# A change to a kernel

A Trainium2 kernel in Tile. Each change is traced through the code before it is run; then its result is given, and at the end why.

## The inputs

From the reference program:

~~~python
D_MODEL = 1024
BATCH = 1
SEQ = 512
DEPTH = 1
D_MIX = D_MODEL
D_NSA = D_MIX // 2
D_CONV = D_MIX - D_NSA
HEAD_DIM = 64
N_HEADS = D_NSA // HEAD_DIM
N_KV = 2
REP = N_HEADS // N_KV
KV_W = N_KV * HEAD_DIM
N_GATES = 3 * N_HEADS
D_IN = D_NSA + 6 * KV_W + N_GATES + 3 * D_CONV
L_CMP = 32
S_CMP = 16
L_SLC = 64
N_SEL = 16
WINDOW = 512
Q_BLOCK = 128
CMP_HIDDEN = 256
CONV_W = 3
D_FF = 2816
N_BUCKETS = 32
MAX_DIST = 128
RMS_EPS = 1e-6
NEG = -1e30
FORCE_BONUS = 1e4
kernel_name = "hybrid_nsa_shortconv_convffn_block"
_drawn_inputs = setup_inputs
def setup_inputs(seed: int = 0) -> dict:
    key = jax.random.key(seed)
    ks = jax.random.split(key, 20)
    def nrm(k, shape, scale):
        return jax.random.normal(k, shape, jnp.float32) * scale
    return {
        'x': nrm(ks[0], (BATCH, SEQ, D_MODEL), 1.0),
        'norm_mix_pre': 1.0 + nrm(ks[1], (DEPTH, D_MODEL), 0.05),
        'norm_mix_post': 1.0 + nrm(ks[2], (DEPTH, D_MODEL), 0.05),
        'norm_ffn_pre': 1.0 + nrm(ks[3], (DEPTH, D_MODEL), 0.05),
        'norm_ffn_post': 1.0 + nrm(ks[4], (DEPTH, D_MODEL), 0.05),
        'w_in': nrm(ks[5], (DEPTH, D_MODEL, D_IN), D_MODEL ** -0.5),
        'pe_cmp_k': nrm(ks[6], (DEPTH, L_CMP, HEAD_DIM), 0.5),
        'pe_cmp_v': nrm(ks[7], (DEPTH, L_CMP, HEAD_DIM), 0.5),
        'w_cmp_k1': nrm(ks[8], (DEPTH, L_CMP * HEAD_DIM, CMP_HIDDEN), (L_CMP * HEAD_DIM) ** -0.5),
        'w_cmp_k2': nrm(ks[9], (DEPTH, CMP_HIDDEN, HEAD_DIM), CMP_HIDDEN ** -0.5),
        'w_cmp_v1': nrm(ks[10], (DEPTH, L_CMP * HEAD_DIM, CMP_HIDDEN), (L_CMP * HEAD_DIM) ** -0.5),
        'w_cmp_v2': nrm(ks[11], (DEPTH, CMP_HIDDEN, HEAD_DIM), CMP_HIDDEN ** -0.5),
        'rel_bias': nrm(ks[12], (N_HEADS, N_BUCKETS), 0.5),
        'conv_mix_w': nrm(ks[13], (DEPTH, CONV_W, D_CONV), CONV_W ** -0.5),
        'w_out': nrm(ks[14], (DEPTH, D_MIX, D_MODEL), D_MIX ** -0.5),
        'w_ffn_up': nrm(ks[15], (DEPTH, D_MODEL, 2 * D_FF), D_MODEL ** -0.5),
        'ffn_conv_w': nrm(ks[16], (DEPTH, CONV_W, 2 * D_FF), CONV_W ** -0.5),
        'w_ffn_down': nrm(ks[17], (DEPTH, D_FF, D_MODEL), D_FF ** -0.5),
    }
def setup_inputs(seed=0):
    import zlib
    import numpy as np
    out = dict(_drawn_inputs(seed))
    spreads = {}
    factors = {'pe_cmp_k': 3.597}
    for name, (base, spread) in spreads.items():
        noise = np.random.default_rng([zlib.crc32(name.encode()), seed]).standard_normal(out[name].shape)
        drawn = base * np.exp(spread * noise) if base else spread * noise
        out[name] = jnp.asarray(drawn.astype(out[name].dtype))
    for name, factor in factors.items():
        out[name] = (out[name] * factor).astype(out[name].dtype)
    return out
~~~

## The kernel

This version passes the check below.

~~~python
import math
from contextlib import ExitStack, nullcontext
import numpy as np
import concourse.bass as bass
import concourse.tile as tile
from concourse import mybir
from concourse._compat import with_exitstack
from concourse.masks import make_identity
F32 = mybir.dt.float32
F32R = mybir.dt.float32r
AF = mybir.ActivationFunctionType
ALU = mybir.AluOpType
AX = mybir.AxisListType
S = 512
D = 1024
P = 128
NT = S // P
KT = D // P
HD = 64
NH = 8
NG = 2
NB = 32
NCMP = 31
DFF = 2816
NF = DFF // P
EPS = 1e-6
BIG = 1e30
ORDER = ("c1 q2:4 h0 q2:4 h1 q3:4 h2 q3:4 h3 g0:4 h4 g0:4 h5 x0:4 h6 x0:4 h7 s b0 "
         "g1 x1 b1 g2 x2 b2 g3 x3 b3")
LOADS = "T0 g w T1 T2 w b T3 T4 T5 w T6 T7 w", "x0 x1 v x2 x3 w"
T_TILES = 20
WARM = 8
def f32(ap):
    return ap.bitcast(F32)
class Stream:
    def __init__(self, tc, nc, raw, ring, items, loads=3, splits=2):
        self.tc, self.nc, self.raw, self.ring, self.items = tc, nc, raw, ring, items
        self.loads, self.splits = loads, splits
        self.raws, self.tiles = [], []
        self.at = 0
        self.early = False
        self.pool_lo = set()
        self.pieces = {}
        self.other = {}
    def _load(self):
        n = len(self.raws)
        src, cols, name = self.items[n][:3]
        t = self.raw.tile([P, 1024], F32, tag="raw", name=f"raw_{name}")
        self.nc.sync.dma_start(t[:, :cols], src)
        self.raws.append(t)
    def _split(self):
        n = len(self.tiles)
        _, cols, name = self.items[n][:3]
        pool, tag, bufs = self.other.get(name, (self.ring, "ring", None))
        t = pool.tile([P, 2, 1024], F32R, tag=tag, bufs=bufs, name=f"w_{name}")
        eng = self.nc.gpsimd if name in self.pool_lo else self.nc.vector
        step = self.pieces.get(name, cols)
        for c in range(0, cols, step):
            cs = slice(c, c + step)
            self.nc.scalar.activation(t[:, 0, cs], self.raws[n][:, cs], AF.Copy)
            eng.tensor_tensor(t[:, 1, cs], self.raws[n][:, cs], f32(t[:, 0, cs]), op=ALU.subtract)
        self.tiles.append(t)
    def ahead(self, splits, loads):
        last = len(self.items)
        while len(self.tiles) < min(self.at + splits, last):
            while len(self.raws) <= len(self.tiles):
                self._load()
            with self.tc.high_priority(30) if self.early else nullcontext():
                self._split()
        while len(self.raws) < min(self.at + loads, last):
            self._load()
    def next(self, ahead=None):
        ahead = self.splits if ahead is None else ahead
        self.ahead(1, 1)
        t = self.tiles[self.at]
        self.at += 1
        self.ahead(ahead, ahead + self.loads)
        return t
@with_exitstack
def block_kernel(ctx: ExitStack, tc: tile.TileContext, a, out):
    nc = tc.nc
    MM = nc.tensor.matmul
    act = nc.scalar.activation
    const = ctx.enter_context(tc.tile_pool(name="const", bufs=1))
    rawp = ctx.enter_context(tc.tile_pool(name="rawp", bufs=3))
    ringp = ctx.enter_context(tc.tile_pool(name="ringp", bufs=4))
    hpool = ctx.enter_context(tc.tile_pool(name="hpool", bufs=1))
    ps = ctx.enter_context(tc.tile_pool(name="ps", bufs=1, space=bass.MemoryType.PSUM))
    dram = ctx.enter_context(tc.tile_pool(name="dram", bufs=1, space=bass.MemoryType.DRAM))
    def bank(tag, bufs, name):
        return ps.tile([P, 512], F32, tag=tag, bufs=bufs, name=name)
    mm_bank = lambda name: bank("mm", 3, name)
    sc_bank = lambda name: bank("sc", 2, name)
    pt_bank = lambda name: bank("pt", 2, name)
    o_bank = lambda name: bank("o", 1, name)
    def split(hi, lo, src):
        act(hi, src, AF.Copy)
        nc.vector.tensor_tensor(lo, src, f32(hi), op=ALU.subtract)
    VK = [0, 2, 5, KT]
    items = [(a["w_v"][:, 280 * VK[n]:280 * VK[n + 1]], 280 * (VK[n + 1] - VK[n]), f"v{n}") for n in range(3)]
    wt = lambda n, name: (a["w_t"][n].rearrange("p k c -> p (k c)"), 1024, name)
    c1 = lambda c: (a["w_c1"][c].rearrange("p l c -> p (l c)"), 1024, f"c1_{c}")
    items += [wt(2, "k0"), wt(3, "k1"), wt(0, "c0"), wt(4, "q0"), wt(5, "q1"), wt(1, "c1")]
    named = {"q2": wt(6, "q2"), "q3": wt(7, "q3")}
    named.update({f"h{c}": c1(c) for c in range(8)})
    named.update({f"{n}{c}": wt(8 + 3 * c + k, f"t{n}{c}") for c in range(4) for k, n in enumerate("gxb")})
    steps = {"s": 1, "q2": 8, "q3": 8, "c1": 8}
    steps.update({f"h{c}": 2 for c in range(8)})
    steps.update({f"{n}{c}": 8 for c in range(4) for n in "gxb"})
    order = []
    for what in ORDER.split():
        name, _, count = what.partition(":")
        order.append((name, int(count) if count else steps[name]))
    assert {n for n, _ in order} == set(steps) and all(sum(c for n, c in order if n == k) == v for k, v in steps.items())
    done_by = lambda names: max(sum(c for _, c in order[:n + 1]) for n, (k, _) in enumerate(order) if k in names)
    PRE1, PRE2, TOTAL = done_by(["q2", "q3", "c1"]), done_by(["s"]), sum(steps.values())
    seen = {"c1"}
    for name, _ in order:
        if name not in seen and name in named:
            items.append(named[name])
            seen.add(name)
    OK = [4, 5, 6, 7, 0, 1, 2, 3]
    items += [(a["w_o"][k * P:(k + 1) * P, :], 1024, f"o{k}") for k in OK]
    UP = [m + h * NF for m in range(NF) for h in range(2)]
    items += [(a["w_u"][m].rearrange("p k c -> p (k c)"), 1024, f"u{m}") for m in UP]
    items += [(a["w_d"][f * P:(f + 1) * P, :], 1024, f"d{f}") for f in range(NF)]
    W = Stream(tc, nc, rawp, ringp, items, loads=0)
    W.pieces["v0"] = 280
    W.pool_lo |= {f"c1_{c}" for c in range(8)}
    def mm3(dst, wh, wl, xh, xl, first, last):
        MM(dst, wh, xh, start=first, stop=False)
        MM(dst, wh, xl, start=False, stop=False)
        MM(dst, wl, xh, start=False, stop=last)
    opool_cm = tc.tile_pool(name="opool", bufs=2)
    opool = opool_cm.__enter__()
    ph1_cm = tc.tile_pool(name="ph1", bufs=1)
    ph1 = ph1_cm.__enter__()
    def r16(name, dt=F32):
        return ph1.tile([P, 4096], dt, tag="r16", bufs=3, name=name)
    def t2(name):
        return ph1.tile([P, 520], F32, tag="t2", bufs=3, name=name)
    startup = tc.manual_schedule()
    startup.__enter__()
    first = const.tile([P, 1], F32, name="first")
    nc.vector.memset(first, 0.0)
    act(first, first, AF.Exp)
    gT = const.tile([P, KT], F32, name="gT")
    xT = r16("xT").rearrange("p (k s) -> p k s", k=KT)
    xt = r16("xt").rearrange("p (t d) -> p t d", t=NT)
    oh = t2("oh")
    relT = const.tile([NB, NH], F32, name="relT")
    zero = ph1.tile([P, S], F32R, tag="pth", bufs=2, name="zero")
    nc.vector.memset(f32(zero), 0.0)
    wu = mm_bank("wu")
    for n in range(WARM):
        MM(wu, zero[:, :P], zero, start=n == 0, stop=n == WARM - 1)
    vec = t2("vec")
    vbig = ph1.tile([NH, P], F32, tag="gz", bufs=1, name="vbig")
    nc.gpsimd.memset(vbig, BIG)
    vd = dram.tile([NH, 640], F32, name="vd")
    def load(what):
        if what == "w":
            W.ahead(0, len(W.raws) + 1)
        elif what == "g":
            nc.sync.dma_start(gT, a["g_mix_pre"])
        elif what == "b":
            nc.sync.dma_start(oh[:NB, :S], a["onehot"])
            nc.sync.dma_start(relT, a["relT"])
        elif what == "v":
            nc.sync.dma_start(vd[:, P - 1:P - 1 + S], vec[:NH, :S])
            nc.sync.dma_start(vd[:, :P - 1], vbig[:, :P - 1])
        elif what[0] == "T":
            k = int(what[1])
            nc.sync.dma_start(xT[:, k, :], a["xT"][k * P:(k + 1) * P, :])
        else:
            t = int(what[1])
            nc.sync.dma_start(xt[:, t, :], a["x"][t * P:(t + 1) * P, :])
    for what in LOADS[0].split():
        load(what)
    mhalf = const.tile([P, 1], F32, name="mhalf")
    nc.gpsimd.memset(mhalf, -0.5)
    ident = const.tile([P, P], F32, name="ident")
    make_identity(nc, ident)
    zc = [ph1.tile([P, NH, 32], F32, name=f"zc{n}") for n in range(2)]
    bd = ph1.tile([P, 2, 4, P], F32R, name="bd")
    for z in zc:
        nc.gpsimd.memset(z, 0.0)
    nc.gpsimd.memset(f32(bd), 0.0)
    G = const.tile([P, NT, 24], F32, name="G")
    KC = const.tile([P, 2, NG, 32], F32R, name="KC")
    VC = const.tile([P, NG, 2, HD], F32R, name="VC")
    def rstd_of(ss, name):
        r = const.tile([P, 1], F32, tag="rstd", bufs=4, name=name)
        nc.gpsimd.tensor_scalar(r, ss[:, 0:1], ss[:, 1:2], EPS, op0=ALU.add, op1=ALU.add)
        nc.gpsimd.tensor_tensor(r, r, mhalf, op=ALU.pow)
        return r
    def stat(name):
        return const.tile([P, 2], F32, tag="stat", bufs=8, name=name)
    hT = hpool.tile([P, 2, KT, S], F32R, name="hT", tag="hT")
    def transposed(dst, t, src, name):
        for q in range(2):
            tr = pt_bank(f"tr_{name}_{t}_{q}")
            for k in range(4):
                nc.tensor.transpose(tr[:, k * P:(k + 1) * P],
                                    src[:, (4 * q + k) * P:(4 * q + k + 1) * P], ident)
            ks, tok = slice(4 * q, 4 * q + 4), slice(t * P, (t + 1) * P)
            split(dst[:, 0, ks, tok], dst[:, 1, ks, tok], tr.rearrange("p (k c) -> p k c", k=4))
    V2 = ph1.tile([P, NT, 2, NG, 2, HD], F32R, name="V2")
    R = const.tile([P, 2, NT], F32, name="R")
    Rb = ph1.tile([P, S], F32, name="Rb")
    ones = ph1.tile([P, P], F32, tag="ptl", bufs=2, name="ones")
    nc.gpsimd.memset(ones, 1.0)
    pvs = [o_bank("pv0"), sc_bank("pv1"), sc_bank("pv2"), pt_bank("pv3")]
    wv = []
    for k in range(KT):
        act(hT[:, 0, k, :], xT[:, k, :], AF.Copy, scale=gT[:, k:k + 1])
        nc.vector.scalar_tensor_tensor(hT[:, 1, k, :], xT[:, k, :], gT[:, k:k + 1], f32(hT[:, 0, k, :]),
                                       op0=ALU.mult, op1=ALU.subtract)
        if k == 1:
            pb = mm_bank("pb")
            MM(pb[:NH, :], relT, oh[:NB, :S], start=True, stop=True)
        if k == 3:
            act(vec[:NH, :S], pb[:NH, :], AF.Copy, scale=-1.0)
            for what in LOADS[1].split():
                load(what)
        if k == 6:
            W.ahead(1, 1)
        if k in VK:
            wv.append(W.next(0))
        w, kk = wv[-1], k - VK[len(wv) - 1]
        mv = w[:, :, kk * 280:kk * 280 + 280]
        for t in range(NT):
            pv, tok = pvs[t][:, :280], slice(t * P, (t + 1) * P)
            MM(pv, hT[:, 0, k, tok], mv[:, 0], start=k == 0, stop=False)
            MM(pv, hT[:, 1, k, tok], mv[:, 0], start=False, stop=False)
            MM(pv, hT[:, 0, k, tok], mv[:, 1], start=False, stop=k == KT - 1)
    dgs = ph1.tile([P, S], F32, tag="pth", bufs=2, name="dgs")
    def square1(t):
        ss = stat(f"ss_{t}")
        act(xt[:, t, :], xt[:, t, :], AF.Square, scale=1.0 / 32.0, accum_out=ss[:, 0:1])
        nc.gpsimd.tensor_scalar(ss[:, 0:1], ss[:, 0:1], 1.0, EPS, op0=ALU.mult, op1=ALU.add)
        nc.gpsimd.tensor_tensor(R[:, 0, t:t + 1], ss[:, 0:1], mhalf, op=ALU.pow)
        nc.vector.tensor_scalar(dgs[:, t * P:(t + 1) * P], ident, R[:, 0, t:t + 1], None, op0=ALU.mult)
    def proj_steps(p, w, k0=0, k1=KT):
        for k in range(k0, k1):
            c = slice(k * P, (k + 1) * P)
            mm3(p, w[:, 0, c], w[:, 1, c], hT[:, 0, k, :], hT[:, 1, k, :], k == 0, k == KT - 1)
            yield
    def proj(name, ahead=None):
        p = mm_bank(f"pp_{name}")
        for _ in proj_steps(p, W.next(ahead)):
            pass
        return p
    for t in range(NT):
        square1(t)
    W.ahead(3, 4)
    pk = [proj("k0", 0), mm_bank("pp_k1")]
    wq = W.next(0)
    for _ in proj_steps(pk[1], wq, 0, 3):
        pass
    prb = mm_bank("prb")
    MM(prb, ones, dgs, start=True, stop=True)
    act(Rb, prb, AF.Copy)
    for _ in proj_steps(pk[1], wq, 3, KT):
        pass
    pc0 = pt_bank("pp_c0")
    W.loads = 3
    wq = W.next(0)
    W.ahead(1, 2)
    for _ in proj_steps(pc0, wq):
        pass
    nc.vector.tensor_scalar(R[:, 1], R[:, 0], -1.0, None, op0=ALU.mult)
    UR = r16("UR").rearrange("p (h u) -> p h u", h=NH)
    for n in range(2):
        nc.sync.dma_start(UR[:, 4 * n:4 * n + 4, :], bass.AP(tensor=vd.tensor, offset=vd.offset + n * 4 * 640,
                                                             ap=[[1, P], [640, 4], [1, S]]))
    def bias(h, u, n, step=1):
        v = UR[:, h, S - 1 - u]
        return bass.AP(tensor=v.tensor, offset=v.offset, ap=[*v.ap, [-step, n]])
    def v_out(t):
        pv = pvs[t]
        r = R[:, 0, t:t + 1]
        src = pv[:, :256].rearrange("p (b d) -> p b d", d=HD)
        v2 = V2[:, t].rearrange("p b g s d -> p (b g) s d")
        act(v2[:, :, 0, :], src, AF.Copy, scale=r)
        nc.vector.scalar_tensor_tensor(v2[:, :, 1, :], src, r, f32(v2[:, :, 0, :]), op0=ALU.mult, op1=ALU.subtract)
        e = const.tile([P, 24], F32, tag="ge", bufs=2, name=f"ge_{t}")
        act(e, pv[:, 256:280], AF.Exp, scale=R[:, 1, t:t + 1])
        nc.vector.tensor_scalar(e, e, 1.0, None, op0=ALU.add)
        nc.vector.reciprocal(G[:, t, :], e)
    startup.__exit__(None, None, None)
    convw = const.tile([P, 4, 3], F32, name="convw")
    ffnw = const.tile([P, 2 * NF, 3], F32, name="ffnw")
    peT = const.tile([P, 2, 16], F32, name="peT")
    nc.sync.dma_start(peT, a["pe"])
    nc.sync.dma_start(convw, a["conv_w"])
    nc.sync.dma_start(ffnw, a["ffn_w"])
    rmask = const.tile([P, 1], F32, name="rmask")
    nc.gpsimd.memset(rmask, 1.0)
    nc.gpsimd.memset(rmask[:NCMP], 0.0)
    def normed(p, name):
        t = t2(name)[:, :S]
        nc.vector.tensor_tensor(t, p, Rb, op=ALU.mult)
        return t
    KK = r16("KK", F32R).rearrange("p (g s j b c) -> p g s j b c", g=NG, s=2, j=NT, b=2)
    for b in range(2):
        t = normed(pk[b], f"kt{b}")
        for g in range(NG):
            own = slice(g * HD, (g + 1) * HD)
            oth = slice((1 - g) * HD, (2 - g) * HD)
            src = t[own, :].rearrange("p (j c) -> p j c", j=NT)
            split(KK[own, g, 0, :, b, :], KK[own, g, 1, :, b, :], src)
            nc.sync.dma_start(f32(KK[oth, g, :, :, b, :]), f32(KK[own, g, :, :, b, :]))
    for t in range(NT):
        v_out(t)
    Q2 = r16("Q2", F32R).rearrange("p (h t) -> p h t", h=NH)
    def queries(qa, p):
        p = normed(p, f"qt{qa}")
        for e in range(2):
            own = slice(e * HD, (e + 1) * HD)
            oth = slice((1 - e) * HD, (2 - e) * HD)
            h = 2 * qa + e
            act(Q2[own, h, :], p[own, :], AF.Copy, scale=-0.125)
            nc.vector.scalar_tensor_tensor(Q2[oth, h, :], p[own, :], -0.125, f32(Q2[own, h, :]),
                                           op0=ALU.mult, op1=ALU.subtract)
    X = opool.tile([P, 16, 2, 2, NG, 32], F32R, tag="o16", name="X")
    nc.vector.memset(f32(X[:, :, :, :, :, NCMP:]), 0.0)
    def blocks(kv, p):
        p = normed(p, f"ct{kv}")
        for lh in range(2):
            x32 = ph1.tile([P, 8, NG, 32], F32, tag="t2", bufs=3, name=f"x32_{kv}_{lh}")
            for lp in range(2):
                for g in range(NG):
                    src = p[g * HD:(g + 1) * HD, :]
                    v = bass.AP(tensor=src.tensor, offset=src.offset + lp + 16 * lh,
                                ap=[src.ap[0], [2, 8], [16, NCMP]])
                    pev = peT[lp * HD:(lp + 1) * HD, kv, lh * 8:lh * 8 + 8]
                    nc.vector.tensor_tensor(
                        x32[lp * HD:(lp + 1) * HD, :, g, :NCMP], v,
                        pev[:, :, None].to_broadcast([HD, 8, NCMP]), op=ALU.add)
            ls = slice(lh * 8, lh * 8 + 8)
            split(X[:, ls, kv, 0, :, :NCMP], X[:, ls, kv, 1, :, :NCMP], x32[:, :, :, :NCMP])
    blocks(0, pc0)
    for qa in range(2):
        queries(qa, proj(f"q{qa}"))
    phs = {}
    def hidden_steps(c):
        if c == 0:
            phs[0] = mm_bank("ph")
        w = W.next()
        for l in range(2):
            l2 = 2 * c + l
            for kv in range(2):
                xs = X[:, l2, kv].rearrange("p s g n -> p (s g n)")
                for s in range(2):
                    cc = slice(l * 512 + kv * 256, l * 512 + kv * 256 + 256)
                    MM(phs[0][:, kv * 256:kv * 256 + 256], xs, w[:, s, cc],
                       start=l2 == 0 and kv == 0 and s == 0, stop=l2 == 15 and kv == 1 and s == 1)
            yield
    def second_layer():
        w2 = ph1.tile([P, 2, 2, HD], F32, tag="gz", bufs=1, name="w2")
        nc.sync.dma_start(w2, a["w_c2"])
        ph = phs[0]
        g1 = t2("g1")
        act(g1[:HD, :S], ph[HD:, :], AF.Copy)
        nc.vector.tensor_tensor(g1[:HD, :S], ph[:HD, :], g1[:HD, :S], op=ALU.add)
        act(g1[:HD, :S], g1[:HD, :S], AF.Gelu_apprx_tanh)
        pg = pt_bank("pg")
        for n in range(4):
            nc.tensor.transpose(pg[:, n * HD:(n + 1) * HD], g1[:HD, n * P:(n + 1) * P], ident[:HD, :HD])
        GT = ph1.tile([P, 2, HD], F32, tag="t2", bufs=3, name="GT")
        GV = ph1.tile([P, 2, NG, 4, 32], F32, tag="t2", bufs=3, name="GV")
        pgv = pg[:, :256].rearrange("p (v f c) -> p v f c", v=2, f=2)
        nc.vector.tensor_copy(GT, pgv[:, 0])
        for g in range(NG):
            nc.vector.tensor_copy(GV[:, :, g], pgv[:, 1, :, None, 32 * g:32 * g + 32].to_broadcast([P, 2, 4, 32]))
        pc = pt_bank("pc")
        for hf in range(2):
            MM(pc[:HD, :HD], w2[:, hf, 0, :], GT[:, hf, :], start=hf == 0, stop=hf == 1)
        split(KC[:HD, 0], KC[:HD, 1], pc[:HD, :HD].rearrange("p (g n) -> p g n", g=NG))
        nc.sync.dma_start(f32(KC[HD:]), f32(KC[:HD]))
        for g in range(NG):
            pvc = pt_bank(f"pvc{g}")
            for hf in range(2):
                MM(pvc[:, :HD], GV[:, hf, g].rearrange("p r n -> p (r n)"), w2[:, hf, 1, :],
                   start=hf == 0, stop=hf == 1)
            split(VC[:, g, 0, :], VC[:, g, 1, :], pvc[:, :HD])
    def c1_steps():
        p = mm_bank("pp_c1")
        yield from proj_steps(p, W.next())
        blocks(1, p)
    def q_steps(qa):
        p = mm_bank(f"pp_q{qa}")
        yield from proj_steps(p, W.next())
        queries(qa, p)
    def s_steps():
        second_layer()
        yield
    oTc = opool.tile([P, 2, 4, S], F32R, tag="o16", name="oTc")
    oTn = opool.tile([P, 2, 4, S], F32R, tag="o16", name="oTn")
    cz, ct = {}, {}
    def g_steps(c):
        p = mm_bank(f"pcg{c}")
        yield from proj_steps(p, W.next())
        z = cz[c] = t2(f"cz{c}")
        nc.vector.tensor_tensor(z[:, 2:S + 2], p, Rb, op=ALU.mult)
        nc.gpsimd.memset(z[:, :2], 0.0)
    def x_steps(c):
        p = mm_bank(f"pxt{c}")
        yield from proj_steps(p, W.next())
        z = cz[c]
        nc.vector.tensor_tensor(z[:, 2:S + 2], p, z[:, 2:S + 2], op=ALU.mult)
        nc.gpsimd.tensor_tensor(z[:, 2:S + 2], z[:, 2:S + 2], Rb, op=ALU.mult)
        t = ct[c] = t2(f"ct{c}")[:, :S]
        nc.gpsimd.tensor_scalar(t, z[:, 2:S + 2], convw[:, c, 2:3], 1.0, op0=ALU.mult, op1=ALU.mult)
        for tap in (1, 0):
            nc.vector.scalar_tensor_tensor(t, z[:, tap:S + tap], convw[:, c, tap:tap + 1], t,
                                           op0=ALU.mult, op1=ALU.add)
        nc.gpsimd.tensor_tensor(t, t, Rb, op=ALU.mult)
    def b_steps(c):
        p = mm_bank(f"pbg{c}")
        yield from proj_steps(p, W.next())
        nc.vector.tensor_tensor(ct[c], p, ct[c], op=ALU.mult)
        split(oTc[:, 0, c, :], oTc[:, 1, c, :], ct[c])
    kinds = {"q": q_steps, "h": hidden_steps, "g": g_steps, "x": x_steps, "b": b_steps}
    def work():
        live = {}
        for name, count in order:
            if name not in live:
                live[name] = (c1_steps() if name == "c1" else s_steps() if name == "s"
                              else kinds[name[0]](int(name[1:])))
            left[name] = left.get(name, steps[name]) - count
            for _ in range(count):
                next(live[name])
                yield
            if not left[name]:
                next(live[name], None)
    left = {}
    filler = work()
    def fill(n):
        for _ in range(n):
            next(filler, None)
    zs, pcs = {}, {}
    def compressed_scores(i):
        pcs[i] = sc_bank(f"pcs{i}")
        pcv = pcs[i].rearrange("p (h s n) -> p h s n", h=NH, s=2)
        for h in range(NH):
            MM(pcv[:, h], Q2[:, h, i * P:(i + 1) * P], KC[:, :, h // 4, :],
               start=True, stop=True)
    def compressed_softmax(i):
        nv = 8 * i + 7
        z = zs[i] = zc[i % 2]
        if i < 2:
            nc.gpsimd.memset(z[:, :, nv:], 0.0)
        pcv = pcs[i].rearrange("p (h s n) -> p h s n", h=NH, s=2)
        zv = z[:, :, :nv]
        u0 = 384 - P * i + 31
        uv = bias(slice(None), u0, nv, 16)
        nc.vector.tensor_tensor(zv, pcv[:, :, 0, :nv], uv, op=ALU.add)
        nc.vector.tensor_tensor(zv, pcv[:, :, 1, :nv], zv, op=ALU.add)
        m = const.tile([P, NH], F32, tag="cm", bufs=2, name=f"cm{i}")
        nc.vector.tensor_reduce(m, zv, axis=AX.X, op=ALU.min)
        nc.vector.tensor_tensor(zv, zv, m[:, :, None].to_broadcast([P, NH, nv]), op=ALU.subtract)
        act(zv, zv, AF.Exp, scale=-1.0)
        sm = const.tile([P, NH], F32, tag="csm", bufs=2, name=f"csm{i}")
        nc.vector.tensor_reduce(sm, zv, axis=AX.X, op=ALU.add)
        nc.vector.reciprocal(sm, sm)
        gv = G[:, i, :].rearrange("p (h b) -> p h b", b=3)[:, :, 0]
        nc.vector.tensor_tensor(sm, sm, gv, op=ALU.mult)
        if i == 0:
            nc.vector.tensor_scalar(sm, sm, rmask, None, op0=ALU.mult)
        nc.vector.tensor_tensor(zv, zv, sm[:, :, None].to_broadcast([P, NH, nv]), op=ALU.mult)
    class Part:
        def __init__(self, i, g, bs):
            self.i, self.g, self.bs, self.n = i, g, bs, f"{i}{g}{bs[0]}"
            self.p, self.nk = {}, P * (i + 1)
            nb = len(bs)
            self.sums = const.tile([P, 4, nb], F32, tag=f"sums{nb}", bufs=2, name=f"sums{self.n}")
            self.mins = const.tile([P, 4, nb], F32, tag=f"mins{nb}", bufs=2, name=f"mins{self.n}")
        def score(self, r):
            i, g, nk = self.i, self.g, self.nk
            h = 4 * g + r
            q = Q2[:, h, i * P:(i + 1) * P]
            sc = sc_bank(f"sc{self.n}{r}")
            p = self.p[r] = ph1.tile([P, S], F32, tag="P", bufs=8, name=f"P{self.n}{r}")
            n = nk * len(self.bs)
            for s in range(2):
                k = KK[:, g, s, :i + 1, self.bs[0], :] if i else KK[:, g, s, 0].rearrange("p b c -> p (b c)")
                MM(sc[:, :n], q, k, start=s == 0, stop=s == 1)
            for b in range(len(self.bs)):
                v = p[:, b * nk:(b + 1) * nk]
                m = self.mins[:, r, b:b + 1]
                nc.vector.tensor_tensor_reduce(v, sc[:, b * nk:(b + 1) * nk], bias(h, 384 - P * i, nk), 1.0, 3e38,
                                               ALU.add, ALU.min, m)
                act(v, v, AF.Exp, bias=m, scale=-1.0, accum_out=self.sums[:, r, b:b + 1])
        def scale(self, r0=0, r1=4):
            i, g, nk, bs = self.i, self.g, self.nk, self.bs
            sums = self.sums[:, r0:r1]
            nc.vector.reciprocal(sums, sums)
            gv = G[:, i, 12 * g:12 * g + 12].rearrange("p (r b) -> p r b", b=3)
            nc.vector.tensor_tensor(sums, sums, gv[:, r0:r1, 1 + bs[0]:2 + bs[-1]], op=ALU.mult)
            for r in range(r0, r1):
                for b in range(len(bs)):
                    v = self.p[r][:, b * nk:(b + 1) * nk]
                    if r == 0:
                        nc.gpsimd.tensor_scalar(v, v, self.sums[:, r, b:b + 1], 1.0, op0=ALU.mult, op1=ALU.mult)
                    else:
                        act(v, v, AF.Copy, scale=self.sums[:, r, b:b + 1])
        def chunks(self):
            return [(b, j) for b in range(len(self.bs)) for j in range(self.i + 1)]
        def turn(self, b, j):
            tr = pt_bank(f"tr{self.n}{b}{j}")
            c0 = b * self.nk + j * P
            for r in range(4):
                nc.tensor.transpose(tr[:, r * P:(r + 1) * P], self.p[r][:, c0:c0 + P], ident)
            pth = ph1.tile([P, S], F32R, tag="pth", bufs=2, name=f"pth{self.n}{b}{j}")
            ptl = ph1.tile([P, S], F32R, tag="ptl", bufs=2, name=f"ptl{self.n}{b}{j}")
            split(pth, ptl, tr)
            return pth, ptl
        def pv(self, o, b, j, pt, first):
            v = V2[:, j, self.bs[b], self.g].rearrange("p s d -> p (s d)")
            MM(o, v, pt[0], start=first, stop=False)
            MM(o, v, pt[1], start=False, stop=False)
    def compressed_turn(i, g):
        tr = pt_bank(f"trc{i}{g}")
        nc.tensor.transpose(tr[:, :P], zs[i][:, 4 * g:4 * g + 4, :].rearrange("p r n -> p (r n)"), ident)
        if i == 0:
            for r in range(4):
                rows = slice(32 * r, 32 * r + 32)
                split(bd[rows, 0, r, :], bd[rows, 1, r, :], tr[rows, :P])
            return
        zt = ph1.tile([P, 2, P], F32R, tag="gz", bufs=1, name=f"zt{i}{g}")
        split(zt[:, 0, :], zt[:, 1, :], tr[:, :P])
        for r in range(4):
            rows = slice(32 * r, 32 * r + 32)
            nc.sync.dma_start(f32(bd[rows, :, r, :]), f32(zt[rows]))
    def compressed_pv(o, g):
        vc = VC[:, g].rearrange("p s d -> p (s d)")
        for s in range(2):
            MM(o, vc, bd[:, s].rearrange("p r c -> p (r c)"), start=False, stop=s == 1)
    def finish(o, i, g):
        tok = slice(i * P, (i + 1) * P)
        t = t2(f"olo{i}{g}")
        act(t[:HD, :S], o[HD:, :], AF.Copy)
        ov = o[:HD, :].rearrange("p (k e c) -> p k e c", e=2, c=P)
        tv = t[:HD, :S].rearrange("p (k e c) -> p k e c", e=2, c=P)
        f = ph1.tile([P, 2, P], F32, tag="gz", bufs=1, name=f"fin{i}{g}")
        for e in range(2):
            nc.vector.tensor_tensor(f[e * HD:(e + 1) * HD], ov[:, :, e, :], tv[:, :, e, :], op=ALU.add)
        split(oTn[:, 0, 2 * g:2 * g + 2, tok], oTn[:, 1, 2 * g:2 * g + 2, tok], f)
    parts = []
    for i in range(NT - 1, -1, -1):
        for g in range(NG):
            parts += [(i, g, (0, 1))] if i == 0 else [(i, g, (0,)), (i, g, (1,))]
    nsteps = len(parts)
    W.early = True
    cur = Part(*parts[0])
    for r in range(4):
        cur.score(r)
        if r % 2:
            cur.scale(r - 1, r + 1)
    o = None
    done = 0
    for n, (i, g, bs) in enumerate(parts):
        nxt = Part(*parts[n + 1]) if n + 1 < nsteps else None
        first, last = bs[0] == 0, bs[-1] == 1
        if n < 2:
            want = (PRE1, PRE2)[n]
        else:
            want = PRE2 + int((TOTAL - PRE2) * ((n - 1) / (nsteps - 2)) ** 1.3)
        inner = int((want - done) * 0.6) if n != 1 else 0
        fill(want - done - inner)
        done = want
        if n == 1:
            compressed_scores(i)
            compressed_softmax(i)
        if first:
            o = o_bank(f"o{i}{g}")
        if last and g == 1 and i:
            compressed_scores(i - 1)
            compressed_softmax(i - 1)
        todo = cur.chunks()
        pend = None
        for m in range(max(4, len(todo))):
            share = inner * (m + 1) // 4 - inner * m // 4 if m < 4 else 0
            if nxt and m < 4:
                nxt.score(m)
                fill(share // 2)
                share -= share // 2
                if m % 2:
                    nxt.scale(m - 1, m + 1)
            pt = None
            if m < len(todo):
                pt = cur.turn(*todo[m])
                if m == 0 and (first if n > 1 else last):
                    compressed_turn(i, g)
            fill(share)
            if pend:
                cur.pv(o, *pend, first and pend[:2] == todo[0])
            pend = (*todo[m], pt) if pt else None
        if pend:
            cur.pv(o, *pend, first and pend[:2] == todo[0])
        if last:
            compressed_pv(o, g)
            finish(o, i, g)
        cur = nxt
    fill(1000)
    ph1_cm.__exit__(None, None, None)
    late = ctx.enter_context(tc.tile_pool(name="late", bufs=1, reuse_waits="tile", side="right"))
    x1 = late.tile([P, NT, D], F32, name="x1")
    h2T = hpool.tile([P, 2, KT, S], F32R, tag="hT", name="h2T")
    LAST_O, LAST = 5, 3
    def token_major(w_tiles, ys, acts, on_half, on_tile, order):
        for t in range(NT):
            for hf in range(2):
                for w, k in zip(w_tiles, order):
                    one(ys[t, hf], acts, w, k, t, hf, False, k == order[-1])
                on_half(t, hf)
            on_tile(t)
    def one(y, acts, w, k, t, hf, first, last):
        oh_, ol_ = acts(k, t)
        cs = slice(hf * 512, (hf + 1) * 512)
        MM(y, oh_, w[:, 0, cs], start=first, stop=False)
        MM(y, ol_, w[:, 0, cs], start=False, stop=False)
        MM(y, oh_, w[:, 1, cs], start=False, stop=last)
    with tc.tile_pool(name="ph2", bufs=1, reuse_waits="tile") as ph2:
        g1t = ph2.tile([P, D], F32, name="g1t")
        g2t = ph2.tile([P, D], F32, name="g2t")
        nc.sync.dma_start(g1t, a["g_mix_post"].broadcast_to([P, D]))
        nc.sync.dma_start(g2t, a["g_ffn_pre"].broadcast_to([P, D]))
        nc.sync.dma_start(x1, a["x"].rearrange("(t p) d -> p t d", p=P))
        for k in OK[-LAST_O:]:
            W.other[f"o{k}"] = (ph2, "wl", LAST_O)
        def oacts(k, t):
            o_ = oTn if k < 4 else oTc
            tok = slice(t * P, (t + 1) * P)
            return o_[:, 0, k % 4, tok], o_[:, 1, k % 4, tok]
        banks = {(0, 0): pt_bank, (0, 1): pt_bank, (1, 0): mm_bank, (1, 1): mm_bank,
                 (2, 0): mm_bank, (2, 1): o_bank, (3, 0): sc_bank, (3, 1): sc_bank}
        sweep = [(1, 0), (1, 1), (2, 0), (3, 0), (3, 1), (0, 0), (0, 1), (2, 1)]
        ys = {th: banks[th](f"y{th[0]}{th[1]}") for th in sweep}
        for n, k in enumerate(OK[:-LAST_O]):
            w = W.next()
            for th in sweep:
                one(ys[th], oacts, w, k, *th, n == 0, False)
        ssq, tts = {}, {}
        def half_done(t, hf):
            if hf == 0:
                ssq[t] = stat(f"ssy{t}")
                tts[t] = ph2.tile([P, D], F32, tag="tt", bufs=3, name=f"tt{t}")
            cs = slice(hf * 512, (hf + 1) * 512)
            junk = ph2.tile([P, S], F32, tag="junk", bufs=2, name=f"jk{t}{hf}")
            act(junk, ys[t, hf], AF.Square, scale=1.0 / 32.0, accum_out=ssq[t][:, hf:hf + 1])
            nc.vector.tensor_tensor(tts[t][:, cs], ys[t, hf], g1t[:, cs], op=ALU.mult)
            if hf == 0 and t >= 2:
                transposed(h2T, t - 2, tts[t - 2], "h2")
        def tile_done(t):
            r = rstd_of(ssq[t], f"rsy{t}")
            s2 = stat(f"ss2_{t}")
            for hf in range(2):
                cs = slice(hf * 512, (hf + 1) * 512)
                nc.vector.scalar_tensor_tensor(x1[:, t, cs], tts[t][:, cs], r, x1[:, t, cs],
                                               op0=ALU.mult, op1=ALU.add)
                act(tts[t][:, cs], x1[:, t, cs], AF.Square, scale=1.0 / 32.0, accum_out=s2[:, hf:hf + 1])
            r = rstd_of(s2, f"rs2_{t}")
            nc.vector.scalar_tensor_tensor(tts[t], x1[:, t, :], r, g2t, op0=ALU.mult, op1=ALU.mult)
        W.ahead(LAST_O + 2, LAST_O + 3)
        wl = [W.next(2) for _ in range(LAST_O)]
        token_major(wl, ys, oacts, half_done, tile_done, OK[-LAST_O:])
        def up_mm(pu, w, cols):
            for k in range(KT):
                c = slice(k * P, (k + 1) * P)
                mm3(pu[:, cols], w[:, 0, c], w[:, 1, c], h2T[:, 0, k, cols], h2T[:, 1, k, cols],
                    k == 0, k == KT - 1)
        early = []
        W.ahead(3, 6)
        for n in range(4):
            w = W.next(max(3 - n, 1))
            pu = (mm_bank if n < 3 else o_bank)(f"pu{n}")
            up_mm(pu, w, slice(0, 256))
            early.append((w, pu))
            if n in (1, 2):
                transposed(h2T, n + 1, tts[n + 1], "h2")
        for w, pu in early:
            up_mm(pu, w, slice(256, 512))
    opool_cm.__exit__(None, None, None)
    ph3 = ctx.enter_context(tc.tile_pool(name="ph3", bufs=1, reuse_waits="tile"))
    aT = ph3.tile([P, NF, 2, S], F32R, name="aT")
    def cv(name):
        return ph3.tile([P, S], F32, tag="cv", bufs=6, name=name)
    def up_conv(m, pu):
        t = cv(f"cv{m}")
        act(t, pu, AF.Copy, scale=ffnw[:, m, 2:3])
        nc.vector.scalar_tensor_tensor(t[:, 1:], pu[:, :S - 1], ffnw[:, m, 1:2], t[:, 1:], op0=ALU.mult, op1=ALU.add)
        nc.vector.scalar_tensor_tensor(t[:, 2:], pu[:, :S - 2], ffnw[:, m, 0:1], t[:, 2:], op0=ALU.mult, op1=ALU.add)
        return t
    ts = {}
    for n, m in enumerate(UP):
        if n < len(early):
            pu = early[n][1]
        else:
            w = W.next()
            pu = mm_bank(f"pu{n}")
            up_mm(pu, w, slice(0, S))
        ts[m] = up_conv(m, pu)
        if m >= NF:
            f = m - NF
            tg, tu = ts[f], ts[m]
            act(tg, tg, AF.Gelu_apprx_tanh)
            nc.vector.tensor_tensor(tg, tg, tu, op=ALU.mult)
            split(aT[:, f, 0, :], aT[:, f, 1, :], tg)
    def dacts(f, t):
        tok = slice(t * P, (t + 1) * P)
        return aT[:, f, 0, tok], aT[:, f, 1, tok]
    banks = {(0, 0): pt_bank, (0, 1): pt_bank, (1, 0): o_bank, (1, 1): sc_bank,
             (2, 0): sc_bank, (2, 1): mm_bank, (3, 0): mm_bank, (3, 1): mm_bank}
    ys = {th: banks[th](f"z{th[0]}{th[1]}") for th in banks}
    for f in range(NF - LAST):
        w = W.next()
        for th in banks:
            one(ys[th], dacts, w, f, *th, f == 0, False)
    gpo = ph3.tile([P, D], F32, name="gpo")
    nc.sync.dma_start(gpo, a["g_ffn_post"].broadcast_to([P, D]))
    fin = {}
    def half_done(t, hf):
        if hf == 0:
            fin[t] = stat(f"ssz{t}")
        junk, tt = cv(f"jz{t}{hf}"), cv(f"tz{t}{hf}")
        act(junk, ys[t, hf], AF.Square, scale=1.0 / 32.0, accum_out=fin[t][:, hf:hf + 1])
        nc.vector.tensor_tensor(tt, ys[t, hf], gpo[:, hf * 512:(hf + 1) * 512], op=ALU.mult)
        fin[t, hf] = tt
    def tile_done(t):
        r = rstd_of(fin[t], f"rsz{t}")
        for hf in range(2):
            cs = slice(hf * 512, (hf + 1) * 512)
            nc.vector.scalar_tensor_tensor(fin[t, hf], fin[t, hf], r, x1[:, t, cs], op0=ALU.mult, op1=ALU.add)
            nc.sync.dma_start(out[t * P:(t + 1) * P, cs], fin[t, hf])
    wl = [W.next(1) for _ in range(LAST)]
    token_major(wl, ys, dacts, half_done, tile_done, list(range(NF - LAST, NF)))
def _bucket_onehot():
    d = np.arange(S)
    df = np.maximum(d, 1).astype(np.float32)
    large = 16 + (np.log(df / np.float32(16)) / np.float32(math.log(8.0)) * np.float32(16)).astype(np.int32)
    bucket = np.where(d < 16, d, np.minimum(large, NB - 1))
    m = np.zeros((NB, S), np.float32)
    m[bucket, d] = 1.0
    return m
def _layout(i):
    w = i["w_in"][0]
    def cols(c0, n=P):
        return w[:, c0:c0 + n].reshape(KT, P, n).transpose(1, 0, 2)
    order = [512, 640, 768, 1024] + [P * q for q in range(4)]
    for c in range(4):
        order += [1816 + P * c, 2328 + P * c, 1304 + P * c]
    w_v = np.concatenate([cols(896), cols(1152, 152)], axis=2).reshape(P, KT * 280)
    c1 = np.stack([i["w_cmp_k1"][0].reshape(16, P, 256), i["w_cmp_v1"][0].reshape(16, P, 256)], axis=2)
    c2 = np.stack([i["w_cmp_k2"][0].reshape(2, P, HD), i["w_cmp_v2"][0].reshape(2, P, HD)], axis=2)
    pe = np.stack([i["pe_cmp_k"][0].reshape(16, P).T, i["pe_cmp_v"][0].reshape(16, P).T], axis=1)
    arrays = {
        "x": i["x"][0],
        "xT": i["x"][0].T,
        "g_mix_pre": i["norm_mix_pre"][0].reshape(KT, P).T, "g_mix_post": i["norm_mix_post"],
        "g_ffn_pre": i["norm_ffn_pre"], "g_ffn_post": i["norm_ffn_post"],
        "w_t": np.stack([cols(c) for c in order]),
        "w_v": w_v,
        "w_c1": c1.reshape(8, 2, P, 512).transpose(0, 2, 1, 3),
        "w_c2": c2.transpose(1, 0, 2, 3),
        "pe": pe,
        "relT": i["rel_bias"].T,
        "onehot": _bucket_onehot(),
        "conv_w": i["conv_mix_w"][0].reshape(3, 4, P).transpose(2, 1, 0),
        "ffn_w": i["ffn_conv_w"][0].reshape(3, 2 * NF, P).transpose(2, 1, 0),
        "w_o": i["w_out"][0],
        "w_u": i["w_ffn_up"][0].reshape(KT, P, 2 * NF, P).transpose(2, 1, 0, 3),
        "w_d": i["w_ffn_down"][0],
    }
    return {k: np.ascontiguousarray(v) for k, v in arrays.items()}
def kernel(**inputs):
    import concourse.bacc as bacc
    from concourse.bass_utils import run_bass_kernel_spmd
    arrays = _layout({k: np.asarray(v) for k, v in inputs.items()})
    nc = bacc.Bacc("TRN2", target_bir_lowering=False, num_devices=1)
    a = {k: nc.dram_tensor(f"in_{k}", v.shape, mybir.dt.from_np(v.dtype), kind="ExternalInput").ap()
         for k, v in arrays.items()}
    out = nc.dram_tensor("out_0", (S, D), F32, kind="ExternalOutput").ap()
    with tile.TileContext(nc) as tc:
        block_kernel(tc, a, out)
    r = run_bass_kernel_spmd(nc, [{f"in_{k}": v for k, v in arrays.items()}], core_ids=[0])
    return r.results[0]["out_0"].reshape(1, S, D)
~~~

## The check

Each version is built for the chip and then run in the instruction-level simulator with its race detector on. The run must end, and the outputs must be finite and agree with the reference within bounds. A version can fail by a data race, a semaphore race, a deadlock, NaN or inf, wrong values, a read of memory that it has not written, or a refusal by the build. The simulator fills memory that was never written with NaN and refuses most reads of bytes that still belong to an earlier tile. Tile gives a tile its slot at its first write; tiles of one tag take their slots in the order in which the code first writes them, while other ready work may be reordered; a deadlock over slots is found when the kernel is built.

## Change 1, to the kernel above

~~~diff
--- before.py
+++ after.py
@@ -25,9 +25,9 @@
 NF = DFF // P
 EPS = 1e-6
 BIG = 1e30
-ORDER = ("c1 q2:4 h0 q2:4 h1 q3:4 h2 q3:4 h3 g0:4 h4 g0:4 h5 x0:4 h6 x0:4 h7 s b0 "
+ORDER = ("c0 c1 q2 q3:4 h0 q3:4 h1 g0:2 h2 g0:2 h3 g0:2 h4 g0:2 h5 x0:4 h6 x0:4 h7 s b0 "
          "g1 x1 b1 g2 x2 b2 g3 x3 b3")
-LOADS = "T0 g w T1 T2 w b T3 T4 T5 w T6 T7 w", "x0 x1 v x2 x3 w"
+LOADS = "g w", "T0 T1 T2 w T3 T4 b T5 w T6 T7 w", "x0 x1 v x2 x3 w"
 T_TILES = 20
 WARM = 8
 def f32(ap):
@@ -38,6 +38,7 @@
         self.loads, self.splits = loads, splits
         self.raws, self.tiles = [], []
         self.at = 0
+        self.queue = nc.sync
         self.early = False
         self.pool_lo = set()
         self.pieces = {}
@@ -46,7 +47,7 @@
         n = len(self.raws)
         src, cols, name = self.items[n][:3]
         t = self.raw.tile([P, 1024], F32, tag="raw", name=f"raw_{name}")
-        self.nc.sync.dma_start(t[:, :cols], src)
+        self.queue.dma_start(t[:, :cols], src)
         self.raws.append(t)
     def _split(self):
         n = len(self.tiles)
@@ -100,11 +101,11 @@
     items = [(a["w_v"][:, 280 * VK[n]:280 * VK[n + 1]], 280 * (VK[n + 1] - VK[n]), f"v{n}") for n in range(3)]
     wt = lambda n, name: (a["w_t"][n].rearrange("p k c -> p (k c)"), 1024, name)
     c1 = lambda c: (a["w_c1"][c].rearrange("p l c -> p (l c)"), 1024, f"c1_{c}")
-    items += [wt(2, "k0"), wt(3, "k1"), wt(0, "c0"), wt(4, "q0"), wt(5, "q1"), wt(1, "c1")]
+    items += [wt(2, "k0"), wt(3, "k1"), wt(4, "q0"), wt(5, "q1"), wt(0, "c0"), wt(1, "c1")]
     named = {"q2": wt(6, "q2"), "q3": wt(7, "q3")}
     named.update({f"h{c}": c1(c) for c in range(8)})
     named.update({f"{n}{c}": wt(8 + 3 * c + k, f"t{n}{c}") for c in range(4) for k, n in enumerate("gxb")})
-    steps = {"s": 1, "q2": 8, "q3": 8, "c1": 8}
+    steps = {"s": 1, "q2": 8, "q3": 8, "c0": 8, "c1": 8}
     steps.update({f"h{c}": 2 for c in range(8)})
     steps.update({f"{n}{c}": 8 for c in range(4) for n in "gxb"})
     order = []
@@ -113,8 +114,8 @@
         order.append((name, int(count) if count else steps[name]))
     assert {n for n, _ in order} == set(steps) and all(sum(c for n, c in order if n == k) == v for k, v in steps.items())
     done_by = lambda names: max(sum(c for _, c in order[:n + 1]) for n, (k, _) in enumerate(order) if k in names)
-    PRE1, PRE2, TOTAL = done_by(["q2", "q3", "c1"]), done_by(["s"]), sum(steps.values())
-    seen = {"c1"}
+    PRE1, PRE2, TOTAL = done_by(["q2", "q3", "c0", "c1"]), done_by(["s"]), sum(steps.values())
+    seen = {"c0", "c1"}
     for name, _ in order:
         if name not in seen and name in named:
             items.append(named[name])
@@ -141,9 +142,6 @@
         return ph1.tile([P, 520], F32, tag="t2", bufs=3, name=name)
     startup = tc.manual_schedule()
     startup.__enter__()
-    first = const.tile([P, 1], F32, name="first")
-    nc.vector.memset(first, 0.0)
-    act(first, first, AF.Exp)
     gT = const.tile([P, KT], F32, name="gT")
     xT = r16("xT").rearrange("p (k s) -> p k s", k=KT)
     xt = r16("xt").rearrange("p (t d) -> p t d", t=NT)
@@ -162,7 +160,7 @@
         if what == "w":
             W.ahead(0, len(W.raws) + 1)
         elif what == "g":
-            nc.sync.dma_start(gT, a["g_mix_pre"])
+            nc.scalar.dma_start(gT, a["g_mix_pre"])
         elif what == "b":
             nc.sync.dma_start(oh[:NB, :S], a["onehot"])
             nc.sync.dma_start(relT, a["relT"])
@@ -175,8 +173,15 @@
         else:
             t = int(what[1])
             nc.sync.dma_start(xt[:, t, :], a["x"][t * P:(t + 1) * P, :])
+    W.queue = nc.scalar
     for what in LOADS[0].split():
         load(what)
+    W.queue = nc.sync
+    for what in LOADS[1].split():
+        load(what)
+    first = const.tile([P, 1], F32, name="first")
+    nc.vector.memset(first, 0.0)
+    act(first, first, AF.Exp)
     mhalf = const.tile([P, 1], F32, name="mhalf")
     nc.gpsimd.memset(mhalf, -0.5)
     ident = const.tile([P, P], F32, name="ident")
@@ -216,12 +221,12 @@
         act(hT[:, 0, k, :], xT[:, k, :], AF.Copy, scale=gT[:, k:k + 1])
         nc.vector.scalar_tensor_tensor(hT[:, 1, k, :], xT[:, k, :], gT[:, k:k + 1], f32(hT[:, 0, k, :]),
                                        op0=ALU.mult, op1=ALU.subtract)
-        if k == 1:
+        if k == 3:
             pb = mm_bank("pb")
             MM(pb[:NH, :], relT, oh[:NB, :S], start=True, stop=True)
-        if k == 3:
+        if k == 4:
             act(vec[:NH, :S], pb[:NH, :], AF.Copy, scale=-1.0)
-            for what in LOADS[1].split():
+            for what in LOADS[2].split():
                 load(what)
         if k == 6:
             W.ahead(1, 1)
@@ -251,32 +256,6 @@
         for _ in proj_steps(p, W.next(ahead)):
             pass
         return p
-    for t in range(NT):
-        square1(t)
-    W.ahead(3, 4)
-    pk = [proj("k0", 0), mm_bank("pp_k1")]
-    wq = W.next(0)
-    for _ in proj_steps(pk[1], wq, 0, 3):
-        pass
-    prb = mm_bank("prb")
-    MM(prb, ones, dgs, start=True, stop=True)
-    act(Rb, prb, AF.Copy)
-    for _ in proj_steps(pk[1], wq, 3, KT):
-        pass
-    pc0 = pt_bank("pp_c0")
-    W.loads = 3
-    wq = W.next(0)
-    W.ahead(1, 2)
-    for _ in proj_steps(pc0, wq):
-        pass
-    nc.vector.tensor_scalar(R[:, 1], R[:, 0], -1.0, None, op0=ALU.mult)
-    UR = r16("UR").rearrange("p (h u) -> p h u", h=NH)
-    for n in range(2):
-        nc.sync.dma_start(UR[:, 4 * n:4 * n + 4, :], bass.AP(tensor=vd.tensor, offset=vd.offset + n * 4 * 640,
-                                                             ap=[[1, P], [640, 4], [1, S]]))
-    def bias(h, u, n, step=1):
-        v = UR[:, h, S - 1 - u]
-        return bass.AP(tensor=v.tensor, offset=v.offset, ap=[*v.ap, [-step, n]])
     def v_out(t):
         pv = pvs[t]
         r = R[:, 0, t:t + 1]
@@ -288,13 +267,32 @@
         act(e, pv[:, 256:280], AF.Exp, scale=R[:, 1, t:t + 1])
         nc.vector.tensor_scalar(e, e, 1.0, None, op0=ALU.add)
         nc.vector.reciprocal(G[:, t, :], e)
-    startup.__exit__(None, None, None)
     convw = const.tile([P, 4, 3], F32, name="convw")
     ffnw = const.tile([P, 2 * NF, 3], F32, name="ffnw")
     peT = const.tile([P, 2, 16], F32, name="peT")
     nc.sync.dma_start(peT, a["pe"])
     nc.sync.dma_start(convw, a["conv_w"])
     nc.sync.dma_start(ffnw, a["ffn_w"])
+    for t in range(NT):
+        square1(t)
+    nc.vector.tensor_scalar(R[:, 1], R[:, 0], -1.0, None, op0=ALU.mult)
+    W.ahead(2, 3)
+    UR = r16("UR").rearrange("p (h u) -> p h u", h=NH)
+    for n in range(2):
+        nc.sync.dma_start(UR[:, 4 * n:4 * n + 4, :], bass.AP(tensor=vd.tensor, offset=vd.offset + n * 4 * 640,
+                                                             ap=[[1, P], [640, 4], [1, S]]))
+    def bias(h, u, n, step=1):
+        v = UR[:, h, S - 1 - u]
+        return bass.AP(tensor=v.tensor, offset=v.offset, ap=[*v.ap, [-step, n]])
+    pk = [proj("k0", 0), mm_bank("pp_k1")]
+    prb = mm_bank("prb")
+    MM(prb, ones, dgs, start=True, stop=True)
+    for t in range(NT):
+        v_out(t)
+    W.ahead(2, 4)
+    act(Rb, prb, AF.Copy)
+    for _ in proj_steps(pk[1], W.next(0)):
+        pass
     rmask = const.tile([P, 1], F32, name="rmask")
     nc.gpsimd.memset(rmask, 1.0)
     nc.gpsimd.memset(rmask[:NCMP], 0.0)
@@ -303,7 +301,7 @@
         nc.vector.tensor_tensor(t, p, Rb, op=ALU.mult)
         return t
     KK = r16("KK", F32R).rearrange("p (g s j b c) -> p g s j b c", g=NG, s=2, j=NT, b=2)
-    for b in range(2):
+    def keys(b):
         t = normed(pk[b], f"kt{b}")
         for g in range(NG):
             own = slice(g * HD, (g + 1) * HD)
@@ -311,8 +309,8 @@
             src = t[own, :].rearrange("p (j c) -> p j c", j=NT)
             split(KK[own, g, 0, :, b, :], KK[own, g, 1, :, b, :], src)
             nc.sync.dma_start(f32(KK[oth, g, :, :, b, :]), f32(KK[own, g, :, :, b, :]))
-    for t in range(NT):
-        v_out(t)
+    keys(0)
+    W.ahead(2, 4)
     Q2 = r16("Q2", F32R).rearrange("p (h t) -> p h t", h=NH)
     def queries(qa, p):
         p = normed(p, f"qt{qa}")
@@ -323,6 +321,15 @@
             act(Q2[own, h, :], p[own, :], AF.Copy, scale=-0.125)
             nc.vector.scalar_tensor_tensor(Q2[oth, h, :], p[own, :], -0.125, f32(Q2[own, h, :]),
                                            op0=ALU.mult, op1=ALU.subtract)
+    pq0 = proj("q0", 0)
+    keys(1)
+    W.ahead(2, 4)
+    pq1 = proj("q1", 0)
+    queries(0, pq0)
+    W.ahead(2, 4)
+    queries(1, pq1)
+    W.loads = 3
+    startup.__exit__(None, None, None)
     X = opool.tile([P, 16, 2, 2, NG, 32], F32R, tag="o16", name="X")
     nc.vector.memset(f32(X[:, :, :, :, :, NCMP:]), 0.0)
     def blocks(kv, p):
@@ -340,9 +347,6 @@
                         pev[:, :, None].to_broadcast([HD, 8, NCMP]), op=ALU.add)
             ls = slice(lh * 8, lh * 8 + 8)
             split(X[:, ls, kv, 0, :, :NCMP], X[:, ls, kv, 1, :, :NCMP], x32[:, :, :, :NCMP])
-    blocks(0, pc0)
-    for qa in range(2):
-        queries(qa, proj(f"q{qa}"))
     phs = {}
     def hidden_steps(c):
         if c == 0:
@@ -385,10 +389,10 @@
                 MM(pvc[:, :HD], GV[:, hf, g].rearrange("p r n -> p (r n)"), w2[:, hf, 1, :],
                    start=hf == 0, stop=hf == 1)
             split(VC[:, g, 0, :], VC[:, g, 1, :], pvc[:, :HD])
-    def c1_steps():
-        p = mm_bank("pp_c1")
+    def c_steps(kv):
+        p = mm_bank(f"pp_c{kv}")
         yield from proj_steps(p, W.next())
-        blocks(1, p)
+        blocks(kv, p)
     def q_steps(qa):
         p = mm_bank(f"pp_q{qa}")
         yield from proj_steps(p, W.next())
@@ -427,7 +431,7 @@
         live = {}
         for name, count in order:
             if name not in live:
-                live[name] = (c1_steps() if name == "c1" else s_steps() if name == "s"
+                live[name] = (c_steps(int(name[1])) if name in ("c0", "c1") else s_steps() if name == "s"
                               else kinds[name[0]](int(name[1:])))
             left[name] = left.get(name, steps[name]) - count
             for _ in range(count):
~~~

### Trace

1. Hunks in order.
- `ORDER` gains `c0`, splits `g0` in twos; `LOADS` has three groups.
- `Stream.queue` picks the DMA queue of `_load` (tag `raw`).
- `items`: q0, q1 now precede c0, c1; `steps`, `PRE1`, `seen` gain `c0`.
- `first` moves after the loads; `gT` and the first weight load go on `nc.scalar`.
- `pb` moves to k=3, `vec` and `LOADS[2]` to k=4.
- Startup block rewritten: `square1`, `UR`, k0, `prb`, `v_out`, k1, `keys`, q0, q1 all sit inside `manual_schedule`; `pc0` (tag `pt`) is removed.
- `blocks(0)` moves into `c_steps` (tag `mm`).

2. Step counts. Cumulative: c0 8, c1 16, q2 24, q3:4 28, h0 30, q3:4 34, h1 36, four g0:2 with h2 to h5 reach 52, x0:4 56, h6 58, x0:4 62, h7 64, s 65. PRE1=34, PRE2=65, TOTAL=1+32+16+96=145. Each name sums to its `steps` value, so the assert holds.

3. Weight order. Items: v0 v1 v2 k0 k1 q0 q1 c0 c1, then by first appearance q2 q3 h0 h1 tg0 h2 h3 h4 h5 tx0 h6 h7 tb0. The `W.next` calls: k=0, 2, 5 take v0 to v2; `proj("k0")`, `W.next(0)`, `proj("q0")`, `proj("q1")` take 3 to 6; the filler starts c0, c1, q2, q3, h0, h1, g0 and onward in the same order. Each consumer gets its own weights.

4. Tag `raw`, three slots, sync queue. `LOADS[0]` loads item 0 by a plain HWDGE copy on ScalarE, which is legal. `LOADS[1]` has three `w`: items 1, 2, 3. Item 3 needs item 0's slot, freed by the split of v0 at k=0. That split needs only raw 0 and earlier ScalarE and VectorE work (`first`, `hT` at k=0, fed by T0 and `gT`, both issued earlier). At k=4 `w` loads item 4, which needs raw 1, split at k=2. `W.ahead(1,1)` at k=6 (at=3) splits item 3. `W.ahead(2,3)` splits item 4 and loads item 5, whose raw 2 was split at k=5. Later: at=4 `ahead(2,4)` splits 5, loads 6, 7; at=5 splits 6, loads 8; at=6 splits 7, loads 9; at=7 splits 8, loads 10. Each load n follows the split of n-3 in program order, so no cycle forms.

5. Tag `ring`, four slots. Split 4 needs tile 0 (read at k=0,1), split 5 tile 1, split 6 tile 2, split 7 tile 3 (k0, already projected), split 8 tile 4 (k1, projected). All readers come earlier. In the filler two tiles are split ahead. With g0 live, h2's `next` splits h4: live are g0, h2, h3, h4. h3's `next` splits h5 into h2's slot, h4's splits x0 into h3's, and h5's comes after g0's last step. Four slots suffice.

6. Tag `r16`, three slots: `xT`, `xt`, `UR`, then `KK`, `Q2`. `KK` and `Q2` need `xT` (last read at k=7) and `xt` (last read in `square1`), both finished before `keys(0)`. `UR` reads `vd`, written by load `v` at k=4 after the activation that fills `vec` from `pb`; `oh` and `relT` come from load `b` before k=3. Columns read: p+u up to 127+511=638, written range 0 to 638.

7. Tag `mm` in startup. `mm_bank("pp_k1")` is called before `prb`, yet slots follow first writes: `wu`, `pb`, pp_k0, `prb`, pp_k1, pp_q0, pp_q1. `wu` has no reader, `pb` is freed at k=4. pp_k0, `prb`, pp_k1 fill three slots. `act(Rb, prb)` frees one, `keys(0)` frees pp_k0 before pp_q0, `keys(1)` frees pp_k1 before pp_q1. `normed` reads `Rb` after that copy; `v_out` reads `R[:, 1]` after its new earlier write. Tag `t2`: `oh`, `vec` are dead early, and kt0, kt1, qt0, qt1 each die within their call.

8. Can part (3,0,(0,)) start earlier than its inputs? It scores heads 0 to 3: `Q2` from `queries(0)` and `queries(1)`, `KK[:, 0]` both halves from `keys(0)`, `G[:, 3]` from `v_out`. All precede `startup.__exit__`.

9. Trip n=0: want=34, inner=int(20.4)=20, `fill(14)` runs c0's eight steps, then `blocks(0)` on the ninth call, and six steps of c1. Shares are 5 per m, reaching 34. `nxt` is (3,0,(1,)), still heads 0 to 3. `X[:, :, 0]` and `X[:, :, 1]` are written after calls 9 and 17; h0 first reads `X` at call 29. The removed `pc0` takes only a `pt` wait with it.

10. Suspicion: `queries(3)` runs only on the call after q3's last step, call 35. Is heads 6, 7 of `Q2` read first? Trip n=1 has inner=0 and `fill(31)` at its top, covering calls 35 to 65, before `compressed_scores(3)` and before `nxt.score` for g=1. `s_steps` calls `second_layer()` before its `yield`, so call 65 writes `KC` and `VC`. Both reads are covered.

11. Tag `mm` in the filler. pp_c0, pp_c1, pp_q2 each free on the call after their end. pp_q3 and `ph` are live together (two slots); pcg0 starts at call 37 after `queries(3)`. pcg0's tail runs at the start of call 51, pxt0 starts at 53, its tail at 63, `ph` is read at 65. At most `ph` plus two others: within three. The interleaved matmuls of g0 and h go to different banks, so `start=True` of one clears no written-bits of the other, by the zero-region rule of the Trainium skill, "PSUM — Partial Sum Buffer".

12. Tag `t2` in the filler. `blocks`: ct{kv} plus two `x32` make three, with no attention `t2` live at n=0 (`last` is false, no `finish`). At `second_layer`: cz0 is dead after x0's tail, ct0 lives until b0. `g1`, `GT`, `GV` with ct0 would make four; `g1` is last read by the transposes into `pg`, which precede `GV`'s first write. So ct0, `GT`, `GV` fit in three. `oTc` takes the second `o16` slot, `oTn` takes `X`'s at `finish` of n=1, after h7.

13. Later trips. TOTAL-PRE2=80 and nsteps=14, the same as before (137-57), so n=2 to 13 keep their quotas; n=13 reaches 145. The interleaving from b0 onward is unaltered by the diff.

14. Weighing. No fault was found in data flow, weight order or slot counts. The code of `manual_schedule` is not printed; the slot checks above hold under strict program order. The riskiest access is the load of item 3 on the sync queue waiting for raw 0's slot, closed by `wv.append(W.next(0))` at k=0, whose inputs are all issued earlier; next is the late `queries(3)`, closed by `fill(want - done - inner)` at n=1. The version is expected to pass.

Verdict before the run: it passes the check (chance of passing: 82 in 100).

### Result

The version passed the check. It also gave the right result on a Trainium2 chip.

## Why change 1 passed

A near version deadlocked:

~~~text
DeadlockException: Deadlock detected!
Tile raw_q2_233 (needed by I-234, InstDMACopy from kernel.py::50) is waiting for a slot of tag 'raw' of pool 'rawp' (bufs=3); all of that tag's slots are held by raw_c0_229, raw_c1_231, raw_q1_227.
If the tiles on a line above must be live at the same time, raise bufs= for their tag or give some of them another tag.
  line 790, in kernel: with tile.TileContext(nc) as tc:
~~~

From that version to this one:

~~~diff
--- before.py
+++ after.py
@@ -28,5 +28,5 @@
 ORDER = ("c0 c1 q2 q3:4 h0 q3:4 h1 g0:2 h2 g0:2 h3 g0:2 h4 g0:2 h5 x0:4 h6 x0:4 h7 s b0 "
          "g1 x1 b1 g2 x2 b2 g3 x3 b3")
-LOADS = "g w", "T0 T1 T2 w T3 T4 b T5 w T6 T7 w", "x0 x1 v x2 x3 w w"
+LOADS = "g w", "T0 T1 T2 w T3 T4 b T5 w T6 T7 w", "x0 x1 v x2 x3 w"
 T_TILES = 20
 WARM = 8
~~~

The tightest place is tag `raw`, three slots under `bufs=3`, inside the `manual_schedule` block. By Tile's slot rule and the code, load n needs the slot of load n-3, which is freed only by the readers in `_split`; so that split must not need anything queued behind the load.

`W.ahead(0, len(W.raws) + 1)` loads `self.at` + 1 items a call, since `ahead` adds `self.at`. With one `w` in `LOADS[2]`, at k=4 (at=2, raws 0 to 3 loaded) the bound is 2+5=7: items 4, 5, 6 (k1, q0, q1) are loaded. With `w w` the second bound is 2+8=10, adding items 7, 8, 9 (c0, c1, q2). That matches the message: `raw_q2_233` waits while `raw_c0_229`, `raw_c1_231`, `raw_q1_227` hold the slots.

q1 is split only by the `W.ahead(2, 4)` after `keys(0)`, where at=5 makes the split bound 7. The near version puts q2's load on the sync queue far earlier, ahead of DMAs such as the `UR` loads and `nc.sync.dma_start(f32(KK[oth, ...` in `keys(0)`; the cycle likely runs through one of these, though the message does not name it.

In the passing version the furthest early load is q1, which needs k0's raw, split by `W.ahead(1, 1)` at k=6, which needs no sync DMA issued after q1's load. q2 is loaded after q1's split, by the next `ahead` call, the one after `keys(1)`. The single `w` keeps it right.

The trace in hindsight. Step 4 examined the deciding tag but miscounted it. "At k=4 `w` loads item 4" stops short: at=2 makes the bound 7, so items 4, 5, 6 load. "loads item 5" at `W.ahead(2,3)` is false: bound 6, nothing loads. "splits 5, loads 6, 7" is false: only 7 loads. "Each load n follows the split of n-3 in program order" is false: loads 3, 5, 6 precede splits 0, 2, 3; those splits need no later sync DMA. Step 12's "`oTc` takes the second `o16` slot, `oTn` takes `X`'s" is false: `finish` at n=1 writes `oTn` first, while b0's tail writes `oTc` only on call 74, so `oTn` takes the second slot and `oTc` takes `X`'s, which h7 has left by then. Step 13's "(137-57)" is right. Step 14 named item 3 as riskiest; item 6 was the thinner margin. The slot checks of steps 4 to 7, as step 14 says, rested on the unprinted `manual_schedule`; the pass settles that the build finds no cycle.

To carry over. When a prefetch call is added or moved in a stream with a fixed slot count, compute its bound with the current position (`self.at`) included. Then check that the split freeing each load's slot needs nothing issued later on the same DMA queue.
